# A change to a kernel

A Trainium2 kernel in Tile. Each change is traced through the code before it is run; then its result is given, and at the end why.

## The inputs

From the reference program:

~~~python
D_MODEL = 1024
BATCH = 1
SEQ = 1024
DEPTH = 1
EPS = 1e-6
CHUNK = 128
GM_GROUPS = 8
GM_GROUP_DIM = 64
GM_WIDTH = GM_GROUPS * GM_GROUP_DIM
WINDOW = 128
Q_HEADS = 8
KV_HEADS = 2
Q_PER_KV = Q_HEADS // KV_HEADS
HEAD_DIM = 64
ATTN_WIDTH = Q_HEADS * HEAD_DIM
KV_WIDTH = KV_HEADS * HEAD_DIM
REL_BUCKETS = 32
REL_MAX_EXACT = REL_BUCKETS // 2
REL_MAX_DIST = 128
N_GROUPS_MOE = 4
EXPERTS_PER_GROUP = 4
N_EXPERTS = N_GROUPS_MOE * EXPERTS_PER_GROUP
TOP_K = 2
EXPERT_FF = 512
MASK_VALUE = -1e30
SPLIT_SIZES = (GM_WIDTH, GM_WIDTH, ATTN_WIDTH, KV_WIDTH, KV_WIDTH, D_MODEL, D_MODEL)
SPLIT_POINTS = tuple(int(v) for v in np.cumsum(SPLIT_SIZES)[:-1])
IN_WIDTH = int(sum(SPLIT_SIZES))
kernel_name = "hybrid_gmlp_swa_sink_hiermoe_block"
_drawn_inputs = setup_inputs
def setup_inputs(seed: int = 0) -> dict:
    key = jax.random.key(seed)
    ks = jax.random.split(key, 20)
    f32 = jnp.float32
    nrm = lambda k, shape, scale: jax.random.normal(k, shape, f32) * scale
    L = DEPTH
    return {
        "x": jax.random.normal(ks[0], (BATCH, SEQ, D_MODEL), f32),
        "attn_norm_g": 1.0 + nrm(ks[1], (L, D_MODEL), 0.02),
        "w_in": nrm(ks[2], (L, D_MODEL, IN_WIDTH), D_MODEL ** -0.5),
        "gm_v_norm_g": 1.0 + nrm(ks[3], (L, GM_WIDTH), 0.02),
        "gm_w_spatial": nrm(ks[4], (L, GM_GROUPS, CHUNK, CHUNK), CHUNK ** -0.5),
        "gm_b_spatial": 1.0 + nrm(ks[5], (L, GM_GROUPS, CHUNK), 0.02),
        "attn_sinks": nrm(ks[6], (L, Q_HEADS), 0.5),
        "rel_bias": nrm(ks[7], (REL_BUCKETS, Q_HEADS), 0.5),
        "w_proj_a": nrm(ks[8], (L, GM_WIDTH, D_MODEL), GM_WIDTH ** -0.5),
        "w_proj_b": nrm(ks[9], (L, ATTN_WIDTH, D_MODEL), ATTN_WIDTH ** -0.5),
        "w_out": nrm(ks[10], (L, D_MODEL, D_MODEL), D_MODEL ** -0.5),
        "ffn_norm_g": 1.0 + nrm(ks[11], (L, D_MODEL), 0.02),
        "router_group_w": nrm(ks[12], (L, D_MODEL, N_GROUPS_MOE), D_MODEL ** -0.5),
        "router_group_b": nrm(ks[13], (L, N_GROUPS_MOE), 0.01),
        "router_expert_w": nrm(ks[14], (L, N_GROUPS_MOE, D_MODEL, EXPERTS_PER_GROUP), D_MODEL ** -0.5),
        "router_expert_b": nrm(ks[15], (L, N_GROUPS_MOE, EXPERTS_PER_GROUP), 0.01),
        "expert_w_gate": nrm(ks[16], (L, N_EXPERTS, D_MODEL, EXPERT_FF), D_MODEL ** -0.5),
        "expert_w_up": nrm(ks[17], (L, N_EXPERTS, D_MODEL, EXPERT_FF), D_MODEL ** -0.5),
        "expert_w_down": nrm(ks[18], (L, N_EXPERTS, EXPERT_FF, D_MODEL), EXPERT_FF ** -0.5),
        "final_norm_g": 1.0 + nrm(ks[19], (D_MODEL,), 0.02),
    }
def setup_inputs(seed=0):
    import zlib
    import numpy as np
    out = dict(_drawn_inputs(seed))
    spreads = {}
    factors = {'attn_norm_g': 2.819,
     'gm_v_norm_g': 25.859,
     'gm_b_spatial': 14.624,
     'attn_sinks': 49.842,
     'router_group_b': 42.664,
     'router_expert_b': 64.0,
     'final_norm_g': 8.038,
     'ffn_norm_g': 8.0}
    for name, (base, spread) in spreads.items():
        noise = np.random.default_rng([zlib.crc32(name.encode()), seed]).standard_normal(out[name].shape)
        drawn = base * np.exp(spread * noise) if base else spread * noise
        out[name] = __import__('jax').numpy.asarray(drawn.astype(out[name].dtype))
    for name, factor in factors.items():
        out[name] = (out[name] * factor).astype(out[name].dtype)
    return out
~~~

## The kernel

This version passes the check below. Parts that the changes do not touch are left out, as marked.

~~~python
import math
from contextlib import ExitStack
import concourse.bass as bass
import concourse.tile as tile
from concourse import mybir
from concourse._compat import with_exitstack
from concourse.masks import make_identity
F32 = mybir.dt.float32
F32R = mybir.dt.float32r
BF16 = mybir.dt.bfloat16
I32 = mybir.dt.int32
AF = mybir.ActivationFunctionType
ALU = mybir.AluOpType
AX = mybir.AxisListType
PSUM = bass.MemoryType.PSUM
DRAM = bass.MemoryType.DRAM
P = 128
H = P // 2
S = 1024
D = 1024
KT = D // P
NT = S // P
HT = 4
HS = HT * P
NH = 8
HD = 64
GM = 512
NG = 8
NE = 16
NGRP = 4
FF = 512
FK = FF // P
EPS = 1e-6
NEG = -1e30
CAP = S
XW = D + 8
NOWHERE = 1 << 20
C_U, C_V, C_Q, C_K, C_VV, C_GA, C_GB = 0, 512, 1024, 1536, 1664, 1792, 2816
RSQRT_C2 = (2.0 ** (-26 / 27), 2.0 ** (-8 / 9), 2.0 ** (-2 / 3))
AHEAD = {('k', 1): (3, 4), ('k', 2): (5,), ('f1', 5): (6, 7), ('f1', 7): (8,), ('y', 0): (9, 10), ('y', 1): (11,)}
LATE = (6, 7)
FIRST = 3
ORDER_AT = {("f1", 5), ("y", 2)}
AHEAD_0 = {('f1', 7): (3, 4), ('y', 0): (5, 6, 7), ('y', 1): (8, 9, 10, 11)}
SPLIT_AT = ((0,), (1,), (2,), (3,)), ((4, 5), (6,), (8,), ())
BESIDE = {
    ("k", 1), ("k", 2), ("k", 3), ("f1", 5), ("f1", 7), ("y", 0), ("y", 1),
}
POOL_LO = (8, 9, 10, 11)
RAW_FIRST = ("t4",) * 4 + ("raw", "raw", "yt", "hT", "early") + ("t4",) * 4 + ("yt", "early")
RAW_NEXT = ("raw",) * 2 + ("t4",) * 4 + ("rawp",) * 3
LOAD_AFTER = {
    **{g: (g + 9,) for g in range(4)}, 4: (15, 16), 5: (17, 18, 19), 6: (13,), 7: (), 8: (14,),
    **{g: (g + 11,) for g in range(9, 13)}, 13: (), 14: (),
}
RSQRT_SEED = float(0x5F3759DF) - 2.0**31 - 13 / 27 * 2.0**23
def dram_ap(ap, offset, dims):
    return bass.AP(tensor=ap.tensor, offset=ap.offset + offset, ap=dims)
@with_exitstack
def kernel_body(
    ctx: ExitStack,
    tc: tile.TileContext,
    x: bass.AP,
    attn_norm_g: bass.AP,
    w_in: bass.AP,
    gm_v_norm_g: bass.AP,
    gm_w_spatial: bass.AP,
    gm_b_spatial: bass.AP,
    attn_sinks: bass.AP,
    rel_bias: bass.AP,
    w_proj_a: bass.AP,
    w_proj_b: bass.AP,
    w_out: bass.AP,
    ffn_norm_g: bass.AP,
    router_group_w: bass.AP,
    router_group_b: bass.AP,
    router_expert_w: bass.AP,
    router_expert_b: bass.AP,
    expert_w_gate: bass.AP,
    expert_w_up: bass.AP,
    expert_w_down: bass.AP,
    final_norm_g: bass.AP,
    c_bucket: bass.AP,
    c_maskrow: bass.AP,
    c_misc: bass.AP,
    out: bass.AP,
    dbg=None,
):
    nc = tc.nc
    x = x[0]
    out = out[0]
    w_in = w_in[0]
    w_proj_a = w_proj_a[0]
    w_proj_b = w_proj_b[0]
    w_out = w_out[0]
    wg = expert_w_gate[0].rearrange("e d f -> (e d) f")
    wu = expert_w_up[0].rearrange("e d f -> (e d) f")
    wd = expert_w_down[0].rearrange("e f d -> (e f) d")
    dram = ctx.enter_context(tc.tile_pool(name="dram", bufs=1, space=DRAM))
    xs_d = dram.tile([NE * CAP, XW], F32, name="xs_d")
    h_d = dram.tile([S, D], F32, name="h_d")
    bias_d = dram.tile([NH, 384], F32, name="bias_d")
    const = ctx.enter_context(tc.tile_pool(name="const", bufs=1))
    small = ctx.enter_context(tc.tile_pool(name="small", bufs=2))
    rawp = ctx.enter_context(tc.tile_pool(name="rawp", bufs=3))
    ringp = ctx.enter_context(tc.tile_pool(name="ringp", bufs=5))
    t4 = ctx.enter_context(tc.tile_pool(name="t4", bufs=6))
    slots = ctx.enter_context(tc.tile_pool(name="slots", bufs=12))
    ps = ctx.enter_context(tc.tile_pool(name="ps", bufs=1, space=PSUM))
    def tmp4(shape, dt, name):
        t = t4.tile([P, XW], F32, tag="t4", name=name)
        n = math.prod(shape[1:])
        v = t[0 : shape[0], 0:n]
        if dt != F32:
            v = v.bitcast(dt)
        if len(shape) > 2:
            names = " ".join("abc"[: len(shape) - 1])
            v = v.rearrange(
                f"p ({names}) -> p {names}", **dict(zip("abc", shape[1:]))
            )
        return v
    t2_pool = []
    def tmp2(name):
        return t2_pool[-1].tile([P, 512], F32, tag="t2", bufs=len(t2_pool) + 1, name=name)
    def slot8(shape, dt, name):
        return slots.tile(shape, dt, tag="s8", name=name)
    def ps_mm(name):
        return ps.tile([P, 512], F32, tag="mm", bufs=4, name=name)
    def ps_tp(name):
        return ps.tile([P, 512], F32, tag="tp", bufs=2, name=name)
    def ps_sc(name):
        return ps.tile([P, 512], F32, tag="sc", bufs=2, name=name)
    ident = const.tile([P, P], F32, name="ident")
    make_identity(nc, ident)
    def split_hi_lo(hi, lo, src, scale=None):
        if scale is None:
            nc.scalar.activation(hi, src, AF.Copy)
            nc.vector.tensor_tensor(lo, src, hi, ALU.subtract)
        else:
            nc.scalar.activation(hi, src, AF.Copy, scale=scale)
            nc.vector.scalar_tensor_tensor(lo, src, scale, hi, ALU.mult, ALU.subtract)
    def granule(name, srcs, lo=nc.vector):
        raw = rawp.tile([P, 1024], F32, tag="raw", name=f"raw_{name}")
        for view, src in srcs:
            nc.sync.dma_start(view(raw), src)
        w = ringp.tile([P, 2, 1024], F32R, tag="w", name=f"w_{name}")
        nc.scalar.activation(w[:, 0, :], raw, AF.Copy)
        lo.tensor_tensor(w[:, 1, :], raw, w[:, 0, :], ALU.subtract)
        return w
    def mm3(acc, lhi, llo, rhi, rlo, start, stop):
        nc.tensor.matmul(acc, lhi, rhi, start=start, stop=False)
        nc.tensor.matmul(acc, lhi, rlo, start=False, stop=False)
        nc.tensor.matmul(acc, llo, rhi, start=False, stop=stop)
    def rsqrt_steps(dst, src, n, name):
        y = small.tile([P, n], I32, tag=f"rs_y{n}", name=f"{name}_y")
        yield nc.vector.tensor_scalar(y, src.bitcast(I32), -0.5, RSQRT_SEED, ALU.mult, ALU.add)
        z = y[:].bitcast(F32)
        for i, c2 in enumerate(RSQRT_C2):
            t = small.tile([P, n], F32, tag=f"rs_t{n}", name=f"{name}_t{i}")
            if n == 1:
                yield nc.vector.scalar_tensor_tensor(t, z, src, z, ALU.mult, ALU.mult)
            else:
                yield nc.vector.tensor_tensor(t, z, z, ALU.mult)
                yield nc.vector.tensor_tensor(t, t, src, ALU.mult)
            nxt = dst
            if i < 2:
                nxt = small.tile([P, n], F32, tag=f"rs_n{n}", name=f"{name}_n{i}")[:]
            yield nc.vector.scalar_tensor_tensor(nxt, t, -3.0 * c2, z, ALU.add, ALU.mult)
            z = nxt
    def rsqrt(*args):
        for _ in rsqrt_steps(*args):
            pass
    def rms_rstd(src, junk, name):
        ssq = small.tile([P, 1], F32, tag="ssq", name=f"{name}_ssq")
        nc.scalar.activation(junk, src, AF.Square, accum_out=ssq)
        ms = small.tile([P, 1], F32, tag="ms", name=f"{name}_ms")
        nc.vector.tensor_scalar(ms, ssq, 1.0 / D, EPS, ALU.mult, ALU.add)
        rstd = small.tile([P, 1], F32, tag="rstd", name=f"{name}_rstd")
        rsqrt(rstd[:], ms[:], 1, name)
        return rstd
    first_rows_of = [0, CAP]
    def first_row(p):
        if p == len(first_rows_of):
            first_rows_of.append(
                nc.values_load(
                    base_i[0:1, p : p + 1], engines=[mybir.EngineType.SP],
                    min_val=0, max_val=(NE - 1) * CAP,
                )
            )
        return first_rows_of[p]
    class Granules:
        def __init__(self):
            self.raw = {}
            self.split_tiles = []
        def srcs(self, g):
            p, k = divmod(g, 12)
            if k < KT:
                rows = bass.ds(first_row(p) + k * P, P)
                return [(lambda r: r[:, 0:FF], wg[rows, :]), (lambda r: r[:, FF : 2 * FF], wu[rows, :])]
            return [(lambda r: r, wd[bass.ds(first_row(p) // 2 + (k - KT) * P, P), :])]
        def load(self, g):
            if g >= 12 * NE:
                return
            at = RAW_FIRST[g] if g < len(RAW_FIRST) else RAW_NEXT[g % 9]
            if at == "rawp":
                raw = rawp.tile([P, 1024], F32, tag="raw", name=f"raw_e{g}")[:]
            elif at == "t4":
                raw = tmp4([P, 1024], F32, f"raw_e{g}")
            elif at == "early":
                raw = early[0][:, 1, :]
            else:
                bufs = 2 if at == "raw" else 1
                raw = moe.tile([P, XW], F32, tag=at, bufs=bufs, name=f"raw_e{g}")[:, 0:1024]
            for view, src in self.srcs(g):
                nc.sync.dma_start(view(raw), src)
            self.raw[g] = raw
        def take(self, g):
            assert g == len(self.split_tiles)
            if g % 15 in (5, 7, 9, 11, 13):
                w = ringp.tile([P, 2, 1024], F32R, tag="w", name=f"w_e{g}")
            else:
                w = slot8([P, 2, 1024], F32R, f"w_e{g}")
            self.split_tiles.append(w)
        def fill(self, g, pool_lo=(), later=None):
            w, k = self.split_tiles[g], g % 12
            raw, hi, low = self.raw[g], w[:, 0, :], w[:, 1, :]
            if k < KT:
                f = g2T[:, k : k + 1]
                nc.scalar.activation(hi, raw, AF.Copy, scale=f)
                def lo():
                    nc.vector.scalar_tensor_tensor(low, raw, f, hi, ALU.mult, ALU.subtract)
            else:
                nc.scalar.activation(hi, raw, AF.Copy)
                eng = nc.gpsimd if k in pool_lo else nc.vector
                def lo():
                    eng.tensor_tensor(low, raw, hi, ALU.subtract)
            if later is None:
                lo()
            else:
                later.append(lo)
        def split(self, g, *args, **kw):
            while len(self.split_tiles) <= g:
                self.take(len(self.split_tiles))
            self.fill(g, *args, **kw)
            for more in LOAD_AFTER.get(g, (g + 9,)):
                self.load(more)
    granules = Granules()
    early = []
    lows = []
    region = ExitStack()
    def load_consts():
        nc.scalar.dma_start(sinks, attn_sinks[0].partition_broadcast(P))
        nc.scalar.dma_start(misc, c_misc.partition_broadcast(P))
        nc.scalar.dma_start(
            bsT, gm_b_spatial[0].rearrange("g t -> t g"), allow_slow_non_contiguous=True
        )
        nc.scalar.dma_start(rbias[:, 0:4], router_group_b[0].partition_broadcast(P))
        nc.scalar.dma_start(
            rbias[:, 4:20], router_expert_b[0].rearrange("g e -> (g e)").partition_broadcast(P)
        )
        nc.scalar.dma_start(rw[:, :, 0:4], router_group_w[0].rearrange("(k p) g -> p k g", p=P))
        for g in range(NGRP):
            nc.scalar.dma_start(
                rw[:, :, 4 + 4 * g : 8 + 4 * g],
                router_expert_w[0, g].rearrange("(k p) e -> p k e", p=P),
            )
        nc.scalar.dma_start(
            g2T, ffn_norm_g[0].rearrange("(k p) -> p k", p=P), allow_slow_non_contiguous=True
        )
    def setup_consts():
        nc.vector.tensor_tensor(rw, rw, g2T[:, :, None].to_broadcast([P, KT, 20]), ALU.mult)
        nc.gpsimd.memset(ones_b, 1.0)
        nc.gpsimd.affine_select(
            out=up_b, in_=ones_b, compare_op=ALU.is_gt, fill=0.0, base=0,
            pattern=[[1, P]], channel_multiplier=-1,
        )
        nc.gpsimd.memset(ecum, 0.0)
        nc.gpsimd.iota(ids, pattern=[[P, NT]], base=0, channel_multiplier=1)
        nc.vector.tensor_copy(iota_p, ids[:, 0:1])
        for e in range(2):
            nc.gpsimd.memset(own[:, e, :], 0.0)
            nc.gpsimd.memset(own[:, e, e : e + 1], 1.0)
        nc.vector.tensor_scalar(iota_h, iota_p, float(H), None, ALU.add)
        slot = tmp4([P, P], I32, "slot")
        nc.gpsimd.iota(slot, pattern=[[1, P]], base=0, channel_multiplier=0)
        nc.vector.tensor_copy(islot, slot)
    nsinks = const.tile([P, NH], F32, name="nsinks")
    sinks = const.tile([P, NH], F32, name="sinks")
    rbias = const.tile([P, 20], F32, name="rbias")
    bsT = const.tile([P, NG], F32, name="bsT")
    rw = const.tile([P, KT, 20], F32, name="rw")
    misc = const.tile([P, 48], F32, name="misc")
    desc4 = misc[:, 0:4]
    ebase = misc[:, 16:32]
    rank_at = misc[:, 32:48]
    ones_b = const.tile([P, P], BF16, name="ones_b")
    up_b = const.tile([P, P], BF16, name="up_b")
    g2T = const.tile([P, KT], F32, name="g2T")
    ids = const.tile([P, NT], I32, name="ids")
    islot = const.tile([P, P], BF16, name="islot")
    iotas = const.tile([P, 2], F32, name="iotas")
    iota_p, iota_h = iotas[:, 0:1], iotas[:, 1:2]
    ecum = const.tile([P, NE], BF16, name="ecum")
    cnt_i = const.tile([P, NE], I32, name="cnt_i")
    dup_i = const.tile([P, NE], I32, name="dup_i")
    dup2_i = const.tile([P, NE], I32, name="dup2_i")
    start_i = const.tile([P, NE], I32, name="start_i")
    base_i = const.tile([P, NE], I32, name="base_i")
    own = const.tile([P, NE, 4], F32, name="own")
    moe = None
    with ExitStack() as dctx:
        dense = dctx.enter_context(tc.tile_pool(name="dense", bufs=1))
        t2_pool.append(dense)
        k2 = [dense.tile([P, 5 * P], F32R, name=f"k2{g}") for g in range(2)]
        klo = dense.tile([P, 5 * P], F32R, name="klo")
        vt = dense.tile([P, 5, 2, P], F32R, name="vt")
        bias = dense.tile([P, NH, 2 * P], F32, name="bias")
        def setup_bias():
            rb = small.tile([32, NH], F32, tag="rb", bufs=1, name="rb")
# ... lines 320 to 375 left out
        def load_gB(src, name):
            g = tmp4([P, D], F32, name)
            nc.scalar.dma_start(g, src.partition_broadcast(P))
            return g
        def proj_T(acc, w, xh):
            for k in range(KT):
                mm3(
                    acc, w[:, 0, k, :], w[:, 1, k, :], xh[0][k // 4][:, k % 4, :], xh[1][k // 4][:, k % 4, :],
                    k == 0, k == KT - 1,
                )
        def col_granule(name, c0):
            return granule(
                name,
                [(lambda r: r[:].rearrange("p (k c) -> p k c", c=P),
                  w_in[:, c0 : c0 + P].rearrange("(k p) c -> p k c", p=P))],
            )[:].rearrange("p s (k c) -> p s k c", c=P)
        def row_granule(name, src, c0, i, lo=nc.vector):
            g = granule(
                f"{name}{i}",
                [(lambda r: r[:].rearrange("p (k c) -> p k c", c=512),
                  src[2 * i * P : (2 * i + 2) * P, c0 : c0 + 512].rearrange("(k p) c -> p k c", p=P))],
                lo,
            )
            return g[:].rearrange("p s (k c) -> p s k c", c=512)
        def row_granules(name, src, c0):
            return [row_granule(name, src, c0, i) for i in range(4)]
        def proj_rows(acc, lhi, llo, gs):
            for k in range(KT):
                g = gs[k // 2]
                mm3(acc, lhi(k), llo(k), g[:, 0, k % 2, :], g[:, 1, k % 2, :], k == 0, k == KT - 1)
# ... lines 406 to 408 left out
            def load(i):
                xts[i] = tmp4([P, D], F32, f"x_{n0 + i}")
                nc.sync.dma_start(xts[i], x[(n0 + i) * P : (n0 + i + 1) * P, :])
# ... lines 412 to 438 left out
        def first_input():
# ... lines 440 to 442 left out
            ):
                steps = normed_input(0, got)
                for lo in ((), (nc.vector,), (nc.gpsimd, nc.vector, nc.gpsimd)):
                    for eng in lo:
                        gs.append(row_granule("gv_0_", w_in, C_V, len(gs), eng))
                    next(steps)
                for _ in steps:
                    pass
            return got["xh"], got["gmg"], gs
        def second_input():
            got = {}
            for _ in normed_input(1, got):
                pass
            return got["xh"], got["gmg"], None
        def half(hf, xh, gmg, gs):
# ... lines 458 to 462 left out
            for i in range(HT):
# ... lines 464 to 473 left out
                st = small.tile([P, 6], F32, tag="bst", name=f"bst_{hf}_{i}")
                nc.vector.bn_stats(st, gv)
                mv = small.tile([P, 2], F32, tag="mv", name=f"mv_{hf}_{i}")
                nc.vector.bn_aggr(mv, st)
                ve = small.tile([P, 1], F32, tag="ve", name=f"ve_{hf}_{i}")
                nc.vector.tensor_scalar(ve, mv[:, 1:2], EPS, None, ALU.add)
                rs = small.tile([P, 1], F32, tag="lnrs", name=f"lnrs_{hf}_{i}")
# ... lines 481 to 566 left out
            def attn_probs(i, g):
# ... lines 568 to 574 left out
                nm = small.tile([P, 4], F32, tag="nm", name=f"nm_{n}_{g}")
                den = small.tile([P, 4], F32, tag="den", name=f"den_{n}_{g}")
# ... lines 577 to 594 left out
                es = small.tile([P, 4], F32, tag="es", name=f"es_{n}_{g}")
# ... lines 596 to 598 left out
                rden = small.tile([P, 4], F32, tag="rden", name=f"rden_{n}_{g}")
# ... lines 600 to 629 left out
            def gate(br, j, c_gate):
                w = col_granule(f"g{br}{j}_{hf}", c_gate + j * P)
                acc = ps_mm(f"ps_g{br}{j}_{hf}")
                proj_T(acc, w, xh)
                th = tmp2(f"th{br}{j}_{hf}")
                return th, nc.scalar.activation(th, acc, AF.Tanh, scale=0.5)
            def proj(br, j, wp, srcT):
                acc = ps_mm(f"ps_p{br}{j}_{hf}")
                pc = slice((j % 2) * P, (j % 2 + 1) * P)
                for k in range(4):
                    mm3(
                        acc, wp[:, 0, k, pc], wp[:, 1, k, pc], srcT[0][:, k, :], srcT[1][:, k, :],
                        k == 0, k == 3,
                    )
                return acc
            def wp_granule(br, j):
                cs = slice(j * P, (j + 2) * P)
                if br == "a":
                    srcs = [(lambda r: r[:].rearrange("p (k c) -> p k c", c=2 * P),
                             w_proj_a[:, cs].rearrange("(k p) c -> p k c", p=P))]
                else:
                    srcs = [
                        (lambda r, g=g: r[g * HD : (g + 1) * HD, :].rearrange("p (k c) -> p k c", c=2 * P),
                         w_proj_b[g * 256 : (g + 1) * 256, cs].rearrange("(k p) c -> p k c", p=HD))
                        for g in range(2)
                    ]
                return granule(f"p{br}{j}_{hf}", srcs)[:].rearrange("p s (k c) -> p s k c", c=2 * P)
            chains = [(i, g) for i in range(HT) for g in range(2)]
            live = []
            for j in range(KT):
# ... lines 660 to 668 left out
                if j > 0:
                    attn_values(*live.pop(0))
            ms = [slot8([P, 2, KT, P], F32R, f"ms{i}_{hf}") for i in range(HT)]
            ths = [gate("b", 0, C_GB)[0]]
            attn_values(*live.pop(0))
            for j in range(KT):
                if j + 1 < KT:
# ... lines 676 to 685 left out
            if hf == 1:
                nonlocal moe
                dctx.close()
                moe = ctx.enter_context(tc.tile_pool(name="moe", bufs=2))
# ... lines 690 to 694 left out
            ssq = small.tile([P, 2, HT], F32, tag="ssq4", name=f"ssq4_{hf}")
            lg = small.tile([P, 2, HT, 20], F32, tag="lg", bufs=1, name=f"lg_{hf}")
            for nh in range(2):
                gs = row_granules(f"wo{nh}_{hf}_", w_out, nh * 512)
                if hf == 1 and nh == 0:
                    early.append(slot8([P, 2, D], F32, "early"))
                    for g in range(9):
                        granules.load(g)
                for i in range(HT):
                    acc = ps_mm(f"ps_o_{hf}_{nh}_{i}")
# ... lines 705 to 710 left out
                    if hf == 1:
                        for g in SPLIT_AT[nh][i]:
                            granules.split(g)
                    if last and i == HT - 1:
                        region.enter_context(
# ... lines 716 to 720 left out
                    if last and i == HT - 1:
                        granules.split(7, later=lows)
                    routed = {i: i for i in range(HT)} if hf == 1 else {1: 0, 3: 2}
                    if nh == 0 or i not in routed:
                        nc.vector.tensor_copy(lg[:, nh, i, :], pl)
                    else:
# ... lines 727 to 731 left out
                        if last and i == HT - 2:
                            while next(steps) != t0 + first:
                                pass
                            waiting = steps
# ... lines 736 to 742 left out
        def logits(n, nh, h, ssq):
# ... lines 744 to 746 left out
            for k in range(4):
                nc.tensor.transpose(pt[:, k * P : (k + 1) * P], h[:, k * P : (k + 1) * P], ident)
            hT = tmp2(f"hT_{n}_{nh}")
            nc.scalar.activation(hT, pt, AF.Copy)
            pl = ps_sc(f"ps_l_{n}_{nh}")
            for k in range(4):
                nc.tensor.matmul(
                    pl[:, 0:20], hT[:, k * P : (k + 1) * P], rw[:, 4 * nh + k, :],
                    start=(k == 0), stop=(k == 3),
                )
            return pl[:, 0:20]
        def small_tile(shape, tag, n):
            return small.tile([P, *shape], F32, tag=tag, name=f"{tag}_{n}")
        def take_turns(*chains):
            chains = list(chains)
            while chains:
                for c in list(chains):
                    if next(c, chains) is chains:
                        chains.remove(c)
                    else:
                        yield
        def first_max(mx, oh, vals, name):
            full = list(oh.shape)
            tag = "g" if name[0] == "g" else "e"
            wide = (slice(None),) * (len(full) - 1) + (None,)
            t = small.tile(full, F32, tag=f"ft_{tag}", name=f"ft_{name}")
            r = small.tile(full[:-1], F32, tag=f"fr_{tag}", name=f"fr_{name}")
            d = desc4[(slice(None),) + (None,) * (len(full) - 2) + (slice(None),)].to_broadcast(full)
            yield nc.vector.tensor_reduce(mx, vals, AX.X, ALU.max)
            yield nc.vector.tensor_tensor(t, vals, mx[wide].to_broadcast(full), ALU.is_ge)
            yield nc.vector.tensor_tensor(t, t, d, ALU.mult)
            yield nc.vector.tensor_reduce(r, t, AX.X, ALU.max)
            yield nc.vector.tensor_tensor(oh, t, r[wide].to_broadcast(full), ALU.is_equal)
        def place(i, hl, oh):
            if i == 0:
                xlate.extend(ps_mm(f"ps_late_{nh}") for nh in range(2))
            for nh in range(2):
                cs = slice(nh * 512, (nh + 1) * 512)
                for j in range(2):
                    nc.tensor.matmul(
                        xlate[nh], oh, hl[:, j, cs], start=(i + j == 0), stop=(i + j == len(LATE))
                    )
        def route(n, hs, ssq, lg, pl):
            T = len(hs)
            if n == LATE[0]:
                xearly.append(early[0][:, 0, :])
                nc.gpsimd.dma_start(xearly[0], xs_d[0:P, 0:D])
            for i, h in enumerate(hs):
# ... lines 795 to 804 left out
            for i, h in enumerate(hs):
# ... lines 806 to 811 left out
                if n + i in LATE:
                    oh = small.tile([P, P], F32R, tag="place", name=f"place_{n}")
# ... lines 814 to 840 left out
            eb = small.tile([P, T, NE], BF16, tag="eb", name=f"eb_{n}")
# ... lines 842 to 849 left out
            def expert_onehot(j, oh):
                nc.vector.tensor_tensor(
                    eoh[:, j].rearrange("p t (g e) -> p (t g) e", e=4), oh,
                    gohw[:, :, None].to_broadcast([P, 4 * T, 4]), ALU.mult,
                )
# ... lines 855 to 893 left out
            si = small.tile([P, 2, T], I32, tag="si", name=f"si_{n}")
            def places():
# ... lines 896 to 903 left out
                if n == LATE[-1]:
                    place(len(late) - 1, *late[-1])
                for j in range(2):
                    yield nc.vector.tensor_tensor(sp[:, j], eoh[:, j], rk, ALU.mult)
# ... lines 908 to 936 left out
        def clear_queues(j):
            if j == 0:
                zero = tmp4([P, XW], F32, "zero")
                nc.gpsimd.memset(zero, 0.0)
                nc.gpsimd.memset(zero[:, D + 4 : D + 5].bitcast(I32), NOWHERE)
                zeros.append(zero)
            for e in (2 * j, 2 * j + 1):
                nc.scalar.dma_start(xs_d[e * CAP : e * CAP + P, :], zeros[0])
# ... lines 945 to 950 left out
        one = small.tile([P, 1], F32, tag="one", bufs=1, name="one")
# ... lines 952 to 961 left out
    def order_experts():
        def square_tile(name):
            t = tmp2(name)
            return t[:, 0 : NE * NE].rearrange("p (a b) -> p a b", b=NE)
        def row_tile(shape, tag, n):
            return small.tile([P, *shape], F32, tag=tag, name=f"{tag}_{n}")
        def inner(v):
            return v[:, None, :].to_broadcast([P, NE, NE])
        def outer(v):
            return v[:, :, None].to_broadcast([P, NE, NE])
        key = row_tile([NE], "rk", "key")
        nc.vector.scalar_tensor_tensor(key, cnt, float(NE * CAP), ebase, ALU.mult, ALU.subtract)
        for e in range(2):
            nc.vector.memset(key[:, e : e + 1], float((4 - e) * S * NE * CAP))
        big = square_tile("big")
        nc.vector.tensor_tensor(big, inner(key), outer(key), ALU.is_gt)
        rank = row_tile([NE], "el", "rank")
        nc.vector.tensor_reduce(rank, big, AX.X, ALU.add)
        at = square_tile("at")
        nc.vector.tensor_tensor(at, inner(rank), outer(rank_at), ALU.is_equal)
        base = row_tile([NE], "cw", "base")
        nc.vector.tensor_tensor(big, at, inner(ebase), ALU.mult)
        nc.vector.tensor_reduce(base, big, AX.X, ALU.add)
        nc.vector.tensor_copy(base_i, base)
        yield
        nc.vector.tensor_tensor(big, at, inner(cnt), ALU.mult)
        nc.vector.tensor_reduce(cnt, big, AX.X, ALU.add)
        nc.vector.tensor_copy(cnt_i[:, 2:NE], cnt[:, 2:NE])
        nc.vector.tensor_reduce(
            own[:, 2:NE], at[:, 2:NE].rearrange("p a (g e) -> p a e g", e=4), AX.X, ALU.add
        )
        place_tables(slice(2, NE), base)
        yield
    def place_tables(ps, base):
        n = ps.stop - ps.start
        cn = cnt[:, ps]
        st = small.tile([P, n], F32, tag="el2", name=f"st_{n}")
        nc.vector.tensor_scalar(st, cn, float(-P), 0.0, ALU.add, ALU.max)
        nc.vector.tensor_tensor(start_i[:, ps], st, base[:, ps], ALU.add)
        dup = small.tile([P, n], F32, tag="oh1", name=f"dup_{n}")
        nc.vector.tensor_scalar(dup, cn, float(P - 1), None, ALU.add)
        up = small.tile([P, n], I32, tag="oh2", name=f"up_{n}")
        nc.vector.tensor_copy(up, dup)
        nc.vector.tensor_scalar(up, up, 7, 7, ALU.logical_shift_right, ALU.logical_shift_left)
        nc.vector.tensor_tensor(dup, up, cn, ALU.subtract)
        for rows, to in ((iota_p, dup_i), (iota_h, dup2_i)):
            far = small.tile([P, n], F32, tag="oh2", name=f"far_{n}")
            nc.vector.tensor_scalar(far, dup, rows, float(NOWHERE), ALU.is_gt, ALU.mult)
            nc.vector.tensor_copy(to[:, ps], far)
    def load_x(src, name, tag="t4", **kw):
        if tag == "t4":
            xt = tmp4([P, XW], F32, f"xt_{name}")
        elif tag == "s8":
            xt = slot8([P, 2 * D], F32, f"xt_{name}")[:, 0:XW]
        else:
            xt = moe.tile([P, XW], F32, tag=tag, bufs=1, name=f"xt_{name}")
        nc.sync.dma_start(xt, src, **kw)
        return xt
    def transpose_x(xt, name, first=4, meta_src=None, xT=None):
        if xT is None:
            xT = slot8([P, 2, KT, P], F32R, f"xT_{name}")
        meta = moe.tile([P, 8], F32, tag="meta", bufs=4, name=f"meta_{name}")
        if meta_src is None:
            nc.gpsimd.tensor_copy(meta, xt[:, D:XW])
        else:
            nc.sync.dma_start(meta, meta_src)
        pts = []
        for q in range(2):
            pt = ps_tp(f"ps_xT_{name}_{q}")
            for k in range(4):
                nc.tensor.transpose(
                    pt[:, k * P : (k + 1) * P], xt[:, (4 * q + k) * P : (4 * q + k + 1) * P], ident
                )
            pts.append(pt[:].rearrange("p (k t) -> p k t", t=P))
        pieces = [(0, first), (first, 4), (4, 8)] if first < 4 else [(0, 4), (4, 8)]
        for k0, k1 in pieces:
            split_hi_lo(
                xT[:, 0, k0:k1, :], xT[:, 1, k0:k1, :], pts[k0 // 4][:, k0 % 4 : k0 % 4 + k1 - k0, :]
            )
        return xT, meta
    def gate_up_of(xT, e, accs):
        gu = [
            g[:].rearrange("p s (m f) -> p s m f", f=FF)
            for g in granules.split_tiles[12 * e : 12 * e + KT]
        ]
        def gate_up(f, k):
            fs = slice(f * 256, (f + 1) * 256)
            mm3(
                accs[f], xT[:, 0, k, :], xT[:, 1, k, :], gu[k][:, 0, :, fs], gu[k][:, 1, :, fs],
                k == 0, k == KT - 1,
            )
        return gate_up
    def expert_tile(
        xT, meta, e, dup, name, at=None, keep=False, bank=ps_mm, bank_T=ps_sc, accs=None, done=0
    ):
        at = at or (lambda step: None)
        dn = granules.split_tiles[12 * e + KT : 12 * e + 12]
        hT = moe.tile([P, 2, FK, P], F32R, tag="hT", bufs=1, name=f"hT_{name}")
        accs = accs or [bank(f"ps_gu_{name}_{f}") for f in range(2)]
        gate_up = gate_up_of(xT, e, accs)
        def hidden(f):
            hid = moe.tile([P, 256], F32, tag="hid", name=f"hid_{name}_{f}")
            nc.scalar.activation(hid, accs[f][:, 0:256], AF.Silu)
            nc.vector.tensor_tensor(hid, hid, accs[f][:, 256:512], ALU.mult)
            return hid
        def hidden_T(f, hid):
            pt = bank_T(f"ps_hT_{name}_{f}")
            for k in range(2):
                nc.tensor.transpose(pt[:, k * P : (k + 1) * P], hid[:, k * P : (k + 1) * P], ident)
            ks = slice(2 * f, 2 * f + 2)
            split_hi_lo(
                hT[:, 0, ks, :], hT[:, 1, ks, :], pt[:, 0 : 2 * P].rearrange("p (k t) -> p k t", t=P)
            )
        for k in range(4):
            if k >= done:
                gate_up(0, k)
                gate_up(1, k)
            at(("k", k))
        for k in range(4, KT):
            gate_up(0, k)
            if k % 2:
                at(("f0", k))
        hid0 = hidden(0)
        gate_up(1, 4)
        gate_up(1, 5)
        at(("f1", 5))
        hidden_T(0, hid0)
        gate_up(1, 6)
        gate_up(1, 7)
        hid1 = hidden(1)
        cw, parts = moe.tile([P, 1], F32, tag="cw", name=f"cw_{name}"), small.tile([P, 4], F32, tag="es")
        nc.vector.tensor_tensor_reduce(
            out=parts, in0=meta[:, 0:4], in1=own[:, e, :], scale=1.0, scalar=0.0,
            op0=ALU.mult, op1=ALU.add, accum_out=cw,
        )
        at(("f1", 7))
        ys = [bank(f"ps_y_{name}_{nh}") for nh in range(2)]
        def down(k):
            order = [(nh, i) for nh in range(2) for i in range(3)]
            if k == 0:
                order.sort(key=lambda o: o[1] == 2)
            for nh, i in order:
                a, b = ((0, 0), (0, 1), (1, 0))[i]
                nc.tensor.matmul(
                    ys[nh], hT[:, a, k, :], dn[k][:, b, nh * 512 : (nh + 1) * 512],
                    start=k + i == 0, stop=k == FK - 1 and i == 2,
                )
        down(0)
        hidden_T(1, hid1)
        at(("y", 0))
        down(1)
        at(("y", 1))
        down(2)
        at(("y", 2))
        down(3)
        idx = meta[:, 4:5].bitcast(I32)
        if keep:
            return ys, cw
        yt = moe.tile([P, XW], F32, tag="yt", bufs=1, name=f"yt_{name}")[:, 0:D]
        nc.scalar.activation(yt[:, 0:512], ys[0], AF.Copy, scale=cw)
        nc.vector.tensor_scalar(yt[:, 512:D], ys[1], cw, None, ALU.mult)
        if dup is not None:
            idx_t = moe.tile([P, 1], I32, tag="idx", name=f"idx_{name}")
            nc.gpsimd.tensor_tensor(idx_t, idx, dup, ALU.add)
            idx = idx_t[:]
        nc.gpsimd.indirect_dma_start(
            out=h_d[:], out_offset=bass.IndirectOffsetOnAxis(ap=idx, axis=0),
            in_=yt, in_offset=None, bounds_check=S - 1, oob_is_err=False, compute_op=ALU.add,
        )
    def first_rows(e):
        return load_x(xs_d[bass.ds(first_row(e), P), :], f"{e}")
    def last_rows(e):
        n = nc.values_load(cnt_i[0:1, e : e + 1], min_val=0, max_val=S)
        start = nc.values_load(
            start_i[0:1, e : e + 1], engines=[mybir.EngineType.SP],
            min_val=0, max_val=NE * CAP - P,
        )
        meta = moe.tile([P, 8], F32, tag="meta2", bufs=1, name=f"meta2_{e}")
        for part in (slice(0, H), slice(H, P)):
            nc.sync.dma_start(meta[part], xs_d[bass.ds(start + H, H), D:XW], cond=n > P)
        return n, load_x(xs_d[bass.ds(start, P), :], f"{e}l", cond=n > P), meta
    def half_tile(xt, xT, meta, e, name, fill):
        w = granules.split_tiles[12 * e : 12 * e + 12]
        gu = [g[:].rearrange("p s (m f) -> p s m f", f=FF) for g in w[:KT]]
        dn = w[KT:]
# ... lines 1147 to 1155 left out
        cw = moe.tile([P, 1], F32, tag="cw", name=f"cw_{name}")
        parts = small.tile([P, 4], F32, tag="es", name=f"own_{name}")
        nc.vector.tensor_tensor_reduce(
            out=parts, in0=meta[:, 0:4], in1=own[:, e, :], scale=1.0, scalar=0.0,
            op0=ALU.mult, op1=ALU.add, accum_out=cw,
        )
        idx = moe.tile([P, 1], I32, tag="idx", name=f"idx_{name}")
        nc.gpsimd.tensor_tensor(idx, meta[:, 4:5].bitcast(I32), dup2_i[:, e : e + 1], ALU.add)
        hT = moe.tile([P, 2, FK, P], F32R, tag="hT", bufs=1, name=f"hT_{name}")[:, 0]
        accs = [ps_sc(f"ps_gu_{name}_{f}") for f in range(2)]
        def gate_up(f, k):
            for b in range(2):
                nc.tensor.matmul(
                    accs[f], xT[:, k, :], gu[k][:, b, :, f * 256 : (f + 1) * 256],
                    start=k + b == 0, stop=k == KT - 1 and b == 1,
                )
        def hidden(f):
            low = tmp2(f"low_{name}_{f}")[hi]
            nc.scalar.activation(low, accs[f][lo], AF.Copy)
            hid = moe.tile([P, 256], F32, tag="hid", name=f"hid_{name}_{f}")[hi]
            nc.vector.tensor_tensor(hid, accs[f][hi, 0:256], low[:, 0:256], ALU.add)
            nc.scalar.activation(hid, hid, AF.Silu)
            nc.vector.tensor_tensor(low[:, 256:512], accs[f][hi, 256:512], low[:, 256:512], ALU.add)
            nc.vector.tensor_tensor(hid, hid, low[:, 256:512], ALU.mult)
            return hid
        def hidden_T(f, hid):
            pt = ps_tp(f"ps_hT_{name}_{f}")[:, 0:P]
            for k in range(2):
                nc.tensor.transpose(
                    pt[:, k * H : (k + 1) * H], hid[:, k * P : (k + 1) * P], ident[hi, hi]
                )
            ks = slice(2 * f, 2 * f + 2)
            split_hi_lo(hT[:, ks, hi], hT[:, ks, lo], pt.rearrange("p (k t) -> p k t", t=H))
        def down(k):
            for nh in range(2):
                for b in range(2):
                    nc.tensor.matmul(
                        ys[nh], hT[:, k, :], dn[k][:, b, nh * 512 : (nh + 1) * 512],
                        start=k + b == 0, stop=k == FK - 1 and b == 1,
                    )
        for k in range(KT):
            gate_up(0, k)
        hid0 = hidden(0)
        for k in range(KT - 1):
            gate_up(1, k)
        hidden_T(0, hid0)
        gate_up(1, KT - 1)
        hid1 = hidden(1)
        fill(1)
        ys = [ps_sc(f"ps_y_{name}_{nh}") for nh in range(2)]
        down(0)
        hidden_T(1, hid1)
        for k in range(1, FK):
            down(k)
        yt = moe.tile([P, XW], F32, tag="yt", bufs=1, name=f"yt_{name}")[hi, 0:D]
        for nh in range(2):
            cs = slice(nh * 512, (nh + 1) * 512)
            low = tmp2(f"ylow_{name}_{nh}")[hi]
            nc.scalar.activation(low, ys[nh][lo], AF.Copy, scale=cw[lo])
            nc.vector.scalar_tensor_tensor(yt[:, cs], ys[nh][hi], cw[hi], low, ALU.mult, ALU.add)
        nc.gpsimd.indirect_dma_start(
            out=h_d[:], out_offset=bass.IndirectOffsetOnAxis(ap=idx[hi], axis=0),
            in_=yt, in_offset=None, bounds_check=S - 1, oob_is_err=False, compute_op=ALU.add,
        )
    def more_tiles(e, n, xlast, mlast, fill, first):
        banks = {"bank": ps_sc, "bank_T": ps_tp}
        xT = slot8([P, 2, KT, P], F32R, f"xT_{e}l")
        for g in first:
            granules.take(g)
        for t in (xT[:, :, 0, :], *(granules.split_tiles[g] for g in first)):
            nc.vector.tensor_copy(t[0:1, 1, 0:1], g2T[0:1, 0:1])
        def last_tile(name):
            with tc.If((n - 1) % P < H) as few:
                half_tile(xlast, xT, mlast, e, f"{name}h", fill)
            with few.Else():
                xl, ml = transpose_x(xlast, f"{name}l", 4, None, xT)
                fill(0)
                def beside(step):
                    if step == ("f1", 7):
                        fill(1)
                expert_tile(xl, ml, e, dup_i[:, e : e + 1], f"{name}l", beside, **banks)
        with tc.If(n > P) as more:
            with tc.If(n <= 2 * P) as two:
                last_tile(f"{e}")
            with two.Else():
                with tc.For_i(1, (n - 1) // P, 1) as j:
                    startm = nc.s_assert_within(
                        j * P + first_row(e), 0, NE * CAP - P,
                        skip_runtime_bounds_check_because="1 <= j < (n - 1) // P <= 7",
                    )
                    xm, mm = transpose_x(
                        load_x(xs_d[bass.ds(startm, P), :], f"{e}m", "yt"), f"{e}m", xT=xT
                    )
                    expert_tile(xm, mm, e, None, f"{e}m", **banks)
                last_tile(f"{e}n")
        with more.Else():
            fill(0)
            fill(1)
    region.enter_context(
        tc.manual_schedule(
            engines={mybir.EngineType.PE, mybir.EngineType.SP, mybir.EngineType.Pool}
        )
    )
    lows[0]()
    xT, meta = transpose_x(xearly[0], "0", 4, xs_d[0:P, D:XW])
    place_tables(slice(0, 2), ebase)
    xnext = first_rows(1)
    n, *lasts = last_rows(0)
    for g in range(9, 15):
        granules.split(g, POOL_LO)
    nc.scalar.activation(one, one, AF.Silu)
    ordering = order_experts()
    for e in range(NE - 1):
        accs = [ps_mm(f"ps_gu_{e}_{f}") for f in range(2)]
        gate_up = gate_up_of(xT, e, accs)
        first = range(12 * e + 12, 12 * e + 12 + (FIRST if e else 0))
        def fill(k):
            gate_up(0, k)
            gate_up(1, k)
            if k == 0:
                for g in first:
                    granules.fill(g)
        more_tiles(e, n, *lasts, fill, first)
        for g in first:
            granules.load(g + 9)
        got = {}
        def ahead(step):
            if e == 0 and step in ORDER_AT:
                next(ordering)
            if step == ("k", 0):
                got["n"] = last_rows(e + 1)
            if step == ("f1", 7):
                got["x"] = transpose_x(xnext, f"{e + 1}")
            for j in (AHEAD if e else AHEAD_0).get(step, ()):
                if 12 * (e + 1) + j < 12 * NE:
                    granules.split(12 * (e + 1) + j, POOL_LO if e + 2 < NE else ())
            if step == ("y", 0) and e + 2 < NE:
                got["next"] = first_rows(e + 2)
        expert_tile(xT, meta, e, None, f"{e}", ahead, accs=accs, done=2)
        n, *lasts = got["n"]
        xT, meta = got["x"]
        xnext = got.get("next")
    e = NE - 1
    fj = slot8([P, 2, D], F32, "fj")
    fgB, junk = fj[:, 0, :], fj[:, 1, :]
    nc.sync.dma_start(fgB, final_norm_g.partition_broadcast(P))
    def token_rows(meta, dup, name, tag="raw"):
        idx = meta[:, 4:5].bitcast(I32)
        if dup is not None:
            idx_t = moe.tile([P, 1], I32, tag="idx", name=f"idx_{name}")
            nc.gpsimd.tensor_tensor(idx_t, idx, dup, ALU.add)
            idx = idx_t[:]
        if tag == "s8":
            hr = slot8([P, 2, D], F32, f"hr_{name}")[:, 0, :]
        else:
            hr = moe.tile([P, D], F32, tag=tag, name=f"hr_{name}")[:]
        nc.gpsimd.memset(hr, 0.0)
        nc.gpsimd.indirect_dma_start(
            out=hr, out_offset=None, in_=h_d[:],
            in_offset=bass.IndirectOffsetOnAxis(ap=idx, axis=0),
            bounds_check=S - 1, oob_is_err=False,
        )
        return hr, idx
    def rstd_steps(rstd, ssq, n, name):
        yield nc.vector.tensor_scalar(ssq, ssq, 1.0 / D, EPS, ALU.mult, ALU.add)
        yield from rsqrt_steps(rstd[:], ssq[:], n, f"n3_{name}")
    def final_rstd(ssq, n, name):
        rstd = small.tile([P, n], F32, tag="rstdf", name=f"rstdf_{name}")
        for _ in rstd_steps(rstd, ssq, n, name):
            pass
        return rstd
    def final_scale(row, rstd, g):
        nc.vector.scalar_tensor_tensor(row, row, rstd, g, ALU.mult, ALU.mult)
    def add_rows(ys, cw, rows, name):
        ssq = small.tile([P, 2], F32, tag="nm", name=f"ssqf_{name}")
        for nh in range(2):
            cs = slice(nh * 512, (nh + 1) * 512)
            nc.vector.scalar_tensor_tensor(rows[:, cs], ys[nh], cw, rows[:, cs], ALU.mult, ALU.add)
            nc.scalar.activation(junk[:, cs], rows[:, cs], AF.Square, accum_out=ssq[:, nh : nh + 1])
        return ssq
    puts = []
    def put(rows, idx):
        p = nc.gpsimd.indirect_dma_start(
            out=out, out_offset=bass.IndirectOffsetOnAxis(ap=idx, axis=0),
            in_=rows, in_offset=None, bounds_check=S - 1, oob_is_err=False,
        )
        for before in puts:
            tc.declare_no_dep(p.ins, before.ins, reason="an expert has a token once")
        puts.append(p)
    def finish(rows, ssq, idx, name, also=()):
        lo, hi = slice(0, 512), slice(512, D)
        nc.gpsimd.tensor_tensor(rows[:, hi], rows[:, hi], fgB[:, hi], ALU.mult)
        for other in also:
            put(*other)
        nc.vector.tensor_tensor(ssq[:, 0:1], ssq[:, 0:1], ssq[:, 1:2], ALU.add)
        rstd = final_rstd(ssq[:, 0:1], 1, name)
        final_scale(rows[:, lo], rstd, fgB[:, lo])
        nc.scalar.activation(rows[:, hi], rows[:, hi], AF.Copy, scale=rstd)
        put(rows, idx)
    rows, idx = token_rows(meta, None, f"{e}")
    hb = []
    for m in range(NT):
        if m < 3:
            h = rawp.tile([P, 1024], F32, tag="raw", name=f"hb_{m}")[:]
# ... lines 1360 to 1363 left out
    ssqs = [small.tile([P, 5 - g], F32, tag="ssq4", name=f"ssqf_{g}") for g in range(2)]
    def squares(m):
        nc.scalar.activation(junk, hb[m], AF.Square, accum_out=ssqs[m // 4][:, m % 4 : m % 4 + 1])
    def all_rows(ys, cw, rows, name):
        rstd = []
        def scale(m):
            row, r = (rows, rstd[0][:, 4:5]) if m is None else (hb[m], rstd[m // 4][:, m % 4 : m % 4 + 1])
            if m in (1, 3, 7, None):
                nc.scalar.activation(row, row, AF.Copy, scale=r)
                nc.gpsimd.tensor_tensor(row, row, fgB, ALU.mult)
            else:
                final_scale(row, r, fgB)
            if m is not None:
                nc.sync.dma_start(out[m * P : (m + 1) * P, :], row)
# ... lines 1378 to 1390 left out
        rstd.append(small.tile([P, 4], F32, tag="rstdf", name=f"rstdf_{name}1"))
        steps = rstd_steps(rstd[1], ssqs[1], 4, f"{name}1")
        for _ in range(6):
            next(steps)
        yield
        scale(3)
# ... lines 1397 to 1407 left out
    def early_squares(step):
        if step == ("y", 1):
            squares(0)
            squares(1)
        elif step == ("y", 2):
            squares(2)
            squares(3)
    other = ps_sc, ps_tp
    ys, cw = expert_tile(xT, meta, e, None, f"{e}", early_squares, keep=True)
    with tc.If(n > P):
        xl, ml = transpose_x(lasts[0], f"{e}l", 1)
        pieces = all_rows(ys, cw, rows, f"{e}a")
        next(pieces)
        rows_l, idx_l = token_rows(ml, dup_i[:, e : e + 1], f"{e}l")
        def beside(step):
            if step in BESIDE:
                next(pieces)
        ys_l, cw_l = expert_tile(xl, ml, e, None, f"{e}l", beside, True, *other)
        finish(
# ... lines 1427 to 1459 left out
_INS = ['x', 'attn_norm_g', 'w_in', 'gm_v_norm_g', 'gm_w_spatial', 'gm_b_spatial', 'attn_sinks',
# ... lines 1461 to 1463 left out
_CONSTS = ['c_bucket', 'c_maskrow', 'c_misc']
_OUTS = [((1, 1024, 1024), 'float32')]
def kernel(**inputs):
# ... lines 1467 to 1474 left out
    for name in _INS + _CONSTS:
        a = _np.ascontiguousarray(inputs[name] if name in inputs else consts[name])
        arrays[f"in_{name}_dram"] = a
        args.append(nc.dram_tensor(f"in_{name}_dram", a.shape, _mybir.dt.from_np(a.dtype), kind="ExternalInput").ap())
    for i, (shape, dtype) in enumerate(_OUTS):
        dt = _mybir.dt.from_np(_np.dtype(dtype))
        args.append(nc.dram_tensor(f"out_{i}_dram", shape, dt, kind="ExternalOutput").ap())
    with _tile.TileContext(nc) as tc:
        kernel_body(tc, *args)
    r = _run(nc, [arrays], core_ids=[0])
    got = tuple(r.results[0][f"out_{i}_dram"] for i in range(len(_OUTS)))
    return got[0]
~~~

## The check

Each version is built for the chip and then run in the instruction-level simulator with its race detector on. The run must end, and the outputs must be finite and agree with the reference within bounds. A version can fail by a data race, a semaphore race, a deadlock, NaN or inf, wrong values, a read of memory that it has not written, or a refusal by the build. The simulator fills memory that was never written with NaN and refuses most reads of bytes that still belong to an earlier tile. Tile gives a tile its slot at its first write; tiles of one tag take their slots in the order in which the code first writes them, while other ready work may be reordered; a deadlock over slots is found when the kernel is built.

## Change 1, to the kernel above

~~~diff
--- before.py
+++ after.py
@@ -40,18 +40,20 @@
 AHEAD = {('k', 1): (3, 4), ('k', 2): (5,), ('f1', 5): (6, 7), ('f1', 7): (8,), ('y', 0): (9, 10), ('y', 1): (11,)}
 LATE = (6, 7)
 FIRST = 3
-ORDER_AT = {("f1", 5), ("y", 2)}
+ORDER_AT = {("y", 2)}
 AHEAD_0 = {('f1', 7): (3, 4), ('y', 0): (5, 6, 7), ('y', 1): (8, 9, 10, 11)}
 SPLIT_AT = ((0,), (1,), (2,), (3,)), ((4, 5), (6,), (8,), ())
 BESIDE = {
     ("k", 1), ("k", 2), ("k", 3), ("f1", 5), ("f1", 7), ("y", 0), ("y", 1),
 }
 POOL_LO = (8, 9, 10, 11)
-RAW_FIRST = ("t4",) * 4 + ("raw", "raw", "yt", "hT", "early") + ("t4",) * 4 + ("yt", "early")
-RAW_NEXT = ("raw",) * 2 + ("t4",) * 4 + ("rawp",) * 3
+RAW_FIRST = (
+    *("t4",) * 4, "raw", "raw", "yt", "hT", "early", "own", "t4", "own", "early", "own", "yt",
+)
+RAW_NEXT = ("raw",) * 2 + ("rawp",) * 3 + ("t4",) * 4
 LOAD_AFTER = {
-    **{g: (g + 9,) for g in range(4)}, 4: (15, 16), 5: (17, 18, 19), 6: (13,), 7: (), 8: (14,),
-    **{g: (g + 11,) for g in range(9, 13)}, 13: (), 14: (),
+    0: (10,), 1: (15,), 2: (16,), 3: (17,), 4: (20, 21, 22, 18), 5: (19,), 6: (14,), 7: (9, 11, 13),
+    8: (12,), 9: (), 10: (23,), 11: (), 12: (), 13: (), 14: (),
 }
 RSQRT_SEED = float(0x5F3759DF) - 2.0**31 - 13 / 27 * 2.0**23
 def dram_ap(ap, offset, dims):
@@ -206,6 +208,10 @@
                 raw = rawp.tile([P, 1024], F32, tag="raw", name=f"raw_e{g}")[:]
             elif at == "t4":
                 raw = tmp4([P, 1024], F32, f"raw_e{g}")
+            elif at == "own":
+                while len(self.split_tiles) <= g:
+                    self.take(len(self.split_tiles))
+                raw = self.split_tiles[g][:, 1, :].bitcast(F32)
             elif at == "early":
                 raw = early[0][:, 1, :]
             else:
@@ -1256,15 +1262,19 @@
             engines={mybir.EngineType.PE, mybir.EngineType.SP, mybir.EngineType.Pool}
         )
     )
-    lows[0]()
+    for g in (9, 11, 13, 10):
+        granules.split(g, POOL_LO, lows if g == 13 else None)
+    lows.pop(0)()
     xT, meta = transpose_x(xearly[0], "0", 4, xs_d[0:P, D:XW])
+    ordering = order_experts()
+    next(ordering)
     place_tables(slice(0, 2), ebase)
+    lows.pop(0)()
     xnext = first_rows(1)
     n, *lasts = last_rows(0)
-    for g in range(9, 15):
+    for g in (12, 14):
         granules.split(g, POOL_LO)
     nc.scalar.activation(one, one, AF.Silu)
-    ordering = order_experts()
     for e in range(NE - 1):
         accs = [ps_mm(f"ps_gu_{e}_{f}") for f in range(2)]
         gate_up = gate_up_of(xT, e, accs)
~~~

### Trace

1. The diff, hunk by hunk.
- `ORDER_AT` loses `("f1", 5)`: one `next(ordering)` is left inside expert 0, at `("y", 2)`.
- `RAW_FIRST`: granules 9, 11, 13 stage in the new place `"own"`, 10 in `t4`, 12 in `early`, 14 in `yt`.
- `RAW_NEXT`: `g % 9` of 2 to 4 goes to `rawp`, 5 to 8 to `t4`.
- `LOAD_AFTER`: a new table of loads after the splits of granules 0 to 14.
- `load`: the `"own"` branch takes split tiles up to `g` and sets `raw = self.split_tiles[g][:, 1, :].bitcast(F32)`, the low plane of an `F32R` tile.
- Prologue: splits 9, 11, 13, 10 move ahead of `transpose_x`, the low part of 13 is deferred into `lows`, and the first half of `order_experts` moves up.
- Only 12 and 14 are split after `last_rows(0)`.

2. Is every granule loaded once, before its split? The splits run 0, 1, 2, 3, then 4, 5, 6, 8, then 7, then 9, 11, 13, 10, 12, 14.
- Loads 0 to 8 are in `half`.
- Loads then follow as 10, 15, 16, 17, 20, 21, 22, 18, 19, 14, 12, then 9, 11, 13 after split 7, and 23 after split 10.
- That covers 9 to 23 once each. Split 15 falls to the default `(g + 9,)` and loads 24.
- 12 is loaded after split 8 and 14 after split 6, both well before their splits. No gap and no repeat.

3. `first_row` for these loads. Granules up to 23 have `p` of 0 or 1 and use the constants `[0, CAP]`. Load 24 has `p = 2` and reads `base_i[0:1, 2:3]`. It follows split 15, at `("f1", 7)` of expert 0. `nc.vector.tensor_copy(base_i, base)` now stands in the prologue, earlier still. Closed.

4. Inputs of the moved `next(ordering)`. It reads `cnt`, `ebase` and `rank_at` and writes `base_i`; the first half does not write `cnt`, so `place_tables(slice(0, 2), ebase)` reads the same values. The writer of `cnt` is left out; the passing prologue reads `cnt` at this very point. `base` (tag `cw` in `small`) now lives from the prologue to `("y", 2)`; the printed expert code takes its `cw` from `moe`, another pool.

5. `t2` slots. `big` and `at` are `tmp2` tiles held until `("y", 2)` of expert 0, now across `more_tiles(0, ...)`, whose `half_tile` takes `low` and `ylow` from `tmp2`. The depth is `bufs=len(t2_pool) + 1`: 3 if `moe` is appended to `t2_pool`. That line is left out. With 3 slots one is free, and each `low` is dead before the next is written: `hid0` ends its reads of `low_0` before `hidden(1)`. With 2 the build would find a deadlock; this cannot be settled from the printed lines.

6. `t4` slots, 6 in all, as `g % 9` gives them.
- 15, 16, 17 have residues 6, 7, 8: `t4`. 18, 19 go to `raw`, 20 to 22 to `rawp`, 23 (residue 5) to `t4`.
- Raws 0 to 3 hold four slots. Each split frees one and loads one: 10, 15, 16, 17.
- Split 10 frees one and load 23 takes one; `first_rows(1)` and `last_rows(0)` add two: 15, 16, 17, 23 and two `xt`, six.
- At `("k", 0)`, `last_rows(1)` needs a slot; `xlast` of expert 0 was last read in `more_tiles`, already past. At `("f1", 7)` `transpose_x(xnext)` and split 15 free two before load 24.
- The count fits with nothing spare. `rawp`: 20 to 22 fill all 3 slots after split 4, and the printed `wo` granules of `nh == 1` were traced before the `i` loop.

7. `ringp` slots, 5. `take` sends `g % 15 in (5, 7, 9, 11, 13)` to tag `w`. The four `wo1` granules hold four slots; split 5 at `i == 0` takes the fifth. The first writes of 9, 11, 13 are now their DMAs, traced after `granules.split(7, later=lows)` at `i == HT - 1`. Their slots come free when the last output projection has read `wo1`, which depends on none of these loads. Write order 5, 7, 9, 11, 13 is the code order. For `s8`, tile 10 is written before `xT_0`, then 12 and 14, one tile earlier than before; the full count of 12 depends on lines left out.

8. Values in the `"own"` path. For `g = 9`, `k = 9`: `hi` is a ScalarE copy of `raw`, then `nc.gpsimd.tensor_tensor(low, raw, hi, subtract)` with `low` and `raw` the same bytes, element for element. `hi` is an input of the subtraction, so the ScalarE read of `raw` ends first. 11 is alike. For `g = 13`, `k = 1`, the deferred `lo` is a VectorE `scalar_tensor_tensor`. `lows` holds the low part of 7, then of 13, and the two `pop(0)` calls run them in that order. All inputs start at partition 0. The arithmetic is unchanged.

9. Legality of the new DMA. `nc.sync.dma_start(view(raw), src)` now writes into a tile declared `F32R` that later feeds `nc.tensor.matmul` as `dn[k][:, b, ...]` and `gu[k][:, 1, :, fs]`. The Trainium skill, page "DMA: Bandwidth & Descriptors", states that a float32r destination always counts as a cast and that a cast may be issued from GpSimd only. The access pattern here is bitcast to `F32`, source and destination both float32, so by operand dtype it is a plain copy and legal on the sync queue. The matmuls read the low plane only after `lo` has rewritten all 1024 columns through the `F32R` view. Whether the build objects to a float32 DMA writer in a tensor consumed as float32r, the Trainium skill does not say. Every other printed writer of such tiles is a compute instruction with an `F32R` output, so this is a new kind of access and an open risk.

10. Order under the manual schedule for PE, SP and Pool. On Pool the subtractions for 9, 11, 10 wait on ScalarE copies, which wait on the DMAs of their own loads, all traced earlier. On SP, load 23 waits at most for a free `t4` slot, at the latest that of raw 10, freed by the Pool subtraction just traced. Load 12 into `early[0][:, 1, :]` is traced after the split of 8 that reads those bytes, and load 14 into `yt` after split 6; both are write-after-read pairs that Tile tracks. No printed wait points forward.

11. Weighing. The load table is complete, the slot counts that can be formed fit, and no moved read precedes its writer. No fault is certain from the printed lines. The riskiest new access is the DMA into `self.split_tiles[g][:, 1, :].bitcast(F32)`; its values are closed by `eng.tensor_tensor(low, raw, hi, ALU.subtract)` and the deferred `lo`, and its dtype by the bitcast. The residual risks, in order, are a build refusal over that write and a slot deadlock on `t2` or `s8`. The forecast is a pass, with moderate confidence.

Verdict before the run: it passes the check (chance of passing: 57 in 100).

### Result

The version deadlocked.

~~~text
DeadlockException: Deadlock detected!
Tile low_0h_0_6128 (needed by I-6062, BassTileConditionalBlock from kernel.py::1243) is waiting for a slot of tag 't2' of pool 'moe' (bufs=3); only 2 of that tag's slots are held (by at_5999, big_5995), but this control-flow block can't start until as many are free as its body uses.
If the tiles on a line above must be live at the same time, raise bufs= for their tag or give some of them another tag.
  line 1492, in kernel: with _tile.TileContext(nc) as tc:
~~~

## Trying a fix

The message says that `t2` of `moe` has 3 slots, that `big` and `at` hold 2, and that the block around `low_0h_0` needs more free before it starts. `half_tile` asks `tmp2` for two `low` and two `ylow` tiles; step 5 counted them one after another, but the block's slots must be free at its start. The added prologue `next(ordering)` writes `big` and `at` before `more_tiles(0, ...)`, while the second half, at `("y", 2)` after that block, still uses both. Neither is released, so the block cannot start. A repair must hold no `t2` tile across the block yet keep `base_i` early. Fresh `big` and `at` in the second half, with `at` recomputed from `rank` in `small`, do this without more `t2` slots.

~~~diff
--- before.py
+++ after.py
@@ -991,4 +991,7 @@
         nc.vector.tensor_copy(base_i, base)
         yield
+        big = square_tile("big")
+        at = square_tile("at")
+        nc.vector.tensor_tensor(at, inner(rank), outer(rank_at), ALU.is_equal)
         nc.vector.tensor_tensor(big, at, inner(cnt), ALU.mult)
         nc.vector.tensor_reduce(cnt, big, AX.X, ALU.add)
~~~

The first pair's last reader is now the reduction into `base`, so all 3 `t2` slots can be free before the block of expert 0. The second pair lives only inside expert 0's `("y", 2)` step and ends before `more_tiles(1, ...)`. `rank` now lives longer in tag `el`, which no later printed line requests. No pool grows. The remaining risk is a `t4` or `s8` deadlock, or a refusal of the `own` loads, hidden by this fault. Chance of passing: 77 in 100.

The patched version was refused by the build.

~~~text
DOES NOT COMPILE: [INTERNAL_ERROR] [NCC_INLA001] Unhandled exception with message: === BIR verification failed ===
Reason: Instruction output is consumed by FP32r matmult I-6180 but is not rounded to FP32r
Instruction: I-5804
Opcode: DMACopy
Instruction Source: (DMACopy: I-5804)Source Kernel "kernel:"File "kernel.py",line 221
Output index: 0
Argument AP:
Access Pattern: [[2048,128],[1,1024]]
Offset: 1024
Memory Location: {w_e9_5803}@SB<0,64384>(128x8192)#Internal DebugInfo: <w_e9_5803||[128, 2, 1024]>
~~~

### A second try, on top of the first

The first try closed the slot deadlock; the build now shows a fault it had hidden. Line 221's `DMACopy` I-5804 writes low plane of `w_e9`, offset 1024 with a row step of 2048, and FP32r matmul I-6180 consumes that tile. The verifier wants this writer to round; the later low subtraction does not excuse the DMA. The change's `own` branch does this for 9, 11 and 13. Rounding in the DMA would lose the low part, so raw data needs F32 tiles. One `ringp` tile can stage 9 and 11: with 5, 7, 9 and 11 it fills five slots, then frees one for 13. Raw 13 goes to `yt` after split 6; 14 takes 10's `t4` slot, and 23 follows 14.

~~~diff
--- before.py
+++ after.py
@@ -49,10 +49,10 @@
 POOL_LO = (8, 9, 10, 11)
 RAW_FIRST = (
-    *("t4",) * 4, "raw", "raw", "yt", "hT", "early", "own", "t4", "own", "early", "own", "yt",
+    *("t4",) * 4, "raw", "raw", "yt", "hT", "early", "own", "t4", "own", "early", "yt", "t4",
 )
 RAW_NEXT = ("raw",) * 2 + ("rawp",) * 3 + ("t4",) * 4
 LOAD_AFTER = {
-    0: (10,), 1: (15,), 2: (16,), 3: (17,), 4: (20, 21, 22, 18), 5: (19,), 6: (14,), 7: (9, 11, 13),
-    8: (12,), 9: (), 10: (23,), 11: (), 12: (), 13: (), 14: (),
+    0: (10,), 1: (15,), 2: (16,), 3: (17,), 4: (20, 21, 22, 18), 5: (19,), 6: (13,), 7: (9, 11),
+    8: (12,), 9: (), 10: (14,), 11: (), 12: (), 13: (), 14: (23,),
 }
 RSQRT_SEED = float(0x5F3759DF) - 2.0**31 - 13 / 27 * 2.0**23
@@ -210,7 +210,7 @@
                 raw = tmp4([P, 1024], F32, f"raw_e{g}")
             elif at == "own":
-                while len(self.split_tiles) <= g:
-                    self.take(len(self.split_tiles))
-                raw = self.split_tiles[g][:, 1, :].bitcast(F32)
+                if g == 9:
+                    self.pair = ringp.tile([P, 2, 1024], F32, tag="w", name="raw_own")
+                raw = self.pair[:, g // 11, :]
             elif at == "early":
                 raw = early[0][:, 1, :]
~~~

No DMA writes a split tile any more, so the writers of 9, 11 and 13 are rounding compute instructions again. The staging pair is released after the subtractions of 9 and 11, before 13 needs its slot. The `t4` tag peaks at six with 15, 16, 17, 14 and two `xt` tiles; 23 then takes the place of 14. No pool grows. A deadlock from ring order or a fault in left-out lines remains possible. Chance of passing: 80 in 100.

The patched version passed the check.

The run confirms that both faults are gone from the build and that the values agree; nothing was run on a chip. The patch cures both. The run of the first try tested the fresh `big` and `at` alone; the two staging hunks ran only together, so neither is proven singly. The first try said that a repair must hold no `t2` tile across the block; that is too strict, since the message also offers a larger `bufs` or another tag. Given up are the staging of 9, 11 and 13 in their own low planes and the earlier places of loads 14 and 23; `at` is now compared twice instead of once.

## Why change 1 failed

The deciding rule comes from the first message: a control-flow block "can't start until as many are free as its body uses". Before the change, `("f1", 5)` and `("y", 2)` put both tiles' lives between the blocks of experts 0 and 1.

The second rule comes from the build's verifier: a DMA write from a kernel input that is consumed by an FP32r matmul has to be rounded to FP32r. The `bitcast(F32)` makes the DMA a plain copy but does not round, and the tile remains the matmul's operand. Before the change the raw rows landed in F32 tiles, and the split tiles were written by compute instructions with an `F32R` output.

On a chip. The build stops while the instructions are being ordered, so no program exists and nothing reaches a chip.

The trace in hindsight. Step 5 found the place and dismissed it: "With 3 slots one is free, and each `low` is dead before the next is written". The count of 3 was right. The step assumed without checking that slots inside a `tc.If` are handed out tile by tile as in straight-line code. A conditional block is scheduled as one unit, so its slot demand had to be set against the one free slot. Step 10's "No printed wait points forward" is false for the same reason: the block waits for slots that only the later `next(ordering)` at `("y", 2)` releases. Step 11 then claimed "the slot counts that can be formed fit".

Step 9 named the access of the second fault and left it as "an open risk". Its point that the later subtraction rewrites every column holds for the values, but the verifier judged the DMA by the matmul that consumes its tile. Step 11's "its dtype by the bitcast" is therefore false. Its list of residual risks, a build refusal over that write and a slot deadlock on `t2` or `s8`, held both real faults, and the forecast still was a pass. The load table of step 2 and the `t4` count of step 6 recount correctly.

To carry over. When a change stretches a tile's life across a `tc.If`, set the slots of that tag that the block's body uses against `bufs` minus the slots held from outside. The patched version is built with the same four tiles of `half_tile` and three slots, so the tile count alone is not the demand, but reuse of one slot inside the block cannot be assumed. When a tile feeds an FP32r matmul, check that each DMA write into it from a kernel input rounds to FP32r: a bitcast on a DMA does not, even if a later instruction overwrites the bytes.
